# A change to a kernel

A Trainium2 kernel in Tile for eight cores. Each change is traced through the code before it is run; then its result is given, and at the end why.

## The inputs

From the reference program:

~~~python
D_MODEL = 1024
BATCH = 1
SEQ = 1024
DEPTH = 1
N_META = 16
Q_BLOCK = 128
ATT_HEADS = 8
ATT_KV_HEADS = 2
HEAD_DIM = 64
ATT_W = ATT_HEADS * HEAD_DIM
KV_W = ATT_KV_HEADS * HEAD_DIM
IDX_HEADS = 8
IDX_DIM = 64
TOPK_MAX = 256
ROPE_THETA = 10000.0
CONV_W = D_MODEL // 2
CONV_K = 3
D_FF = 256 * ((8 * D_MODEL // 3 + 255) // 256)
LN_EPS = 1e-5
DEEPNORM_ALPHA = (2.0 * DEPTH) ** 0.25
DEEPNORM_BETA = (8.0 * DEPTH) ** -0.25
PROJ_WIDTHS = (ATT_W, KV_W, KV_W, IDX_HEADS * IDX_DIM, IDX_DIM, IDX_HEADS,
               CONV_W, CONV_W, CONV_W, D_MODEL, D_MODEL)
PROJ_W = sum(PROJ_WIDTHS)
kernel_name = "hybrid_dsa_shortconv_macaron_deepnorm"
_drawn_inputs = setup_float32
def setup_float32(seed: int = 0) -> dict:
    key = jax.random.key(0)
    ks = jax.random.split(key, 20)
    f32 = jnp.float32
    def nrm(k, shape, fan_in, scale=1.0):
        return jax.random.normal(k, shape, f32) * (scale * fan_in ** -0.5)
    def gain(k):
        return 1.0 + 0.02 * jax.random.normal(k, (DEPTH, D_MODEL), f32)
    def bias(k):
        return 0.02 * jax.random.normal(k, (DEPTH, D_MODEL), f32)
    beta = DEEPNORM_BETA
    return {
        "x": jax.random.normal(ks[0], (BATCH, SEQ, D_MODEL), f32),
        "meta_tokens": jax.random.normal(ks[1], (N_META, D_MODEL), f32),
        "ffn1_w_gate": nrm(ks[2], (DEPTH, D_MODEL, D_FF), D_MODEL),
        "ffn1_w_up": nrm(ks[3], (DEPTH, D_MODEL, D_FF), D_MODEL),
        "ffn1_w_down": nrm(ks[4], (DEPTH, D_FF, D_MODEL), D_FF, beta),
        "ln1_g": gain(ks[5]),
        "ln1_b": bias(ks[6]),
        "w_in": nrm(ks[7], (DEPTH, D_MODEL, PROJ_W), D_MODEL),
        "conv_w": nrm(ks[8], (DEPTH, CONV_K, CONV_W), CONV_K),
        "w_att_out": nrm(ks[9], (DEPTH, ATT_W, D_MODEL), ATT_W, beta),
        "w_conv_out": nrm(ks[10], (DEPTH, CONV_W, D_MODEL), CONV_W, beta),
        "w_o": nrm(ks[11], (DEPTH, D_MODEL, D_MODEL), D_MODEL, beta),
        "ln2_g": gain(ks[12]),
        "ln2_b": bias(ks[13]),
        "ffn2_w_gate": nrm(ks[14], (DEPTH, D_MODEL, D_FF), D_MODEL),
        "ffn2_w_up": nrm(ks[15], (DEPTH, D_MODEL, D_FF), D_MODEL),
        "ffn2_w_down": nrm(ks[16], (DEPTH, D_FF, D_MODEL), D_FF, beta),
        "ln3_g": gain(ks[17]),
        "ln3_b": bias(ks[18]),
    }
def setup_float32(seed=0):
    import zlib
    import numpy as np
    out = dict(_drawn_inputs(seed))
    spreads = {}
    factors = {'meta_tokens': 6.29,
     'w_att_out': 2.788,
     'ln2_g': 2.864,
     'ln2_b': 2.72,
     'ln3_g': 2.875,
     'ln3_b': 2.903}
    for name, (base, spread) in spreads.items():
        noise = np.random.default_rng([zlib.crc32(name.encode()), seed]).standard_normal(out[name].shape)
        drawn = base * np.exp(spread * noise) if base else spread * noise
        out[name] = __import__('jax').numpy.asarray(drawn.astype(out[name].dtype))
    for name, factor in factors.items():
        out[name] = (out[name] * factor).astype(out[name].dtype)
    return out
def setup_inputs():
    return {k: jnp.asarray(v).astype(jnp.bfloat16) for k, v in setup_float32(0).items()}
~~~

## The kernel

This version passes the check below. Parts that the changes do not touch are left out, as marked.

~~~python
import ml_dtypes
import numpy as np
import concourse.bass as bass
import concourse.tile as tile
from concourse import mybir, dve_ops
from concourse.replica_groups import get_cc_xor_peer_info
A = mybir.AluOpType
AF = mybir.ActivationFunctionType
F32 = mybir.dt.float32
BF16 = mybir.dt.bfloat16
I32 = mybir.dt.int32
X = mybir.AxisListType.X
NM = 16
ALPHA = 2.0 ** 0.25
EPS = 1e-5
FFH = 1408
NEG = -1.0e30
TOPK = 256
CW = 64 + 64 + 4
EXT = 20
EOWN = 18
def input_shard_spec():
    return {
        "ffn1_w_gate": (None, None, "hbm"),
        "ffn1_w_up": (None, None, "hbm"),
        "ffn1_w_down": (None, "hbm", None),
    }
# ... lines 28 to 43 left out
    ident = np.eye(128, dtype=np.float32)
    causal = np.where(np.arange(1024)[None, :] > np.arange(1024)[:, None], NEG, 0.0).astype(ml_dtypes.bfloat16)
    return percore.reshape(8 * 128, CW), meta, ident, causal
def kernel(tc, ins, outs):
    with tc.manual_schedule(engines={mybir.EngineType.PE, mybir.EngineType.Activation, mybir.EngineType.DVE, mybir.EngineType.SP, mybir.EngineType.Pool}):
        _kernel(tc, ins, outs)
def _kernel(tc, ins, outs):
# ... lines 51 to 60 left out
    V, S, P, T = nc.vector, nc.scalar, nc.gpsimd, nc.tensor
# ... lines 62 to 67 left out
    ):
        def big():
            return ps.tile([128, 2, 512], F32, name="b2", tag="b2", bufs=3)
        def small(dt=F32):
            return ps.tile([128, 512 if dt == F32 else 1024], dt, name="b1", tag="b1", bufs=2)
        def warm(n, where=None):
            t = small()[:] if where is None else where()[:, 0, :]
            for _ in range(n):
                T.matmul(t, wz[:, 0:128], wz[:], start=True, stop=True)
        def wslot():
            return wp.tile([128, 4096], BF16, name="w", tag="w")
        wz = cp.tile([128, 512], BF16, name="wz")
        V.memset(wz[:], 0.0)
        warm(7)
        x_own = ap.tile([128, 1024], BF16, name="x_own")
        x_oth = ap.tile([128, 1024], BF16, name="x_oth", tag="scr0")
        x_ext = ap.tile([EXT, 1024], BF16, name="x_ext")
        ident_f = ap.tile([128, 128], F32, name="ident_f")
# ... lines 86 to 95 left out
        def hold(t, trig):
            if trig is not None:
                trig[0](t[0:1, 0:1], trig[1])
        def load_gu(wg, wu, c0, n, trig=None):
            t = wslot()
            hold(t, trig)
            v = t[:, 0:16 * n].rearrange("p (h k f) -> p h k f", h=2, k=8)
            nc.sync.dma_start(out=v[:, 0], in_=wg.rearrange("(k p) f -> p k f", p=128)[:, :, c0:c0 + n])
            nc.sync.dma_start(out=v[:, 1], in_=wu.rearrange("(k p) f -> p k f", p=128)[:, :, c0:c0 + n])
            return v
        def load_rows(w, r0, nr, trig=None):
            t = wslot()
            hold(t, trig)
            v = t[:, 0:nr * 1024].rearrange("p (k f) -> p k f", k=nr)
            nc.sync.dma_start(out=v, in_=w[r0 * 128:(r0 + nr) * 128, :].rearrange("(k p) f -> p k f", p=128))
            return v
        def load_win(c0, n, trig=None):
            t = wslot()
            hold(t, trig)
            v = t[:, 0:8 * n].rearrange("p (k f) -> p k f", k=8)
            nc.sync.dma_start(out=v, in_=w_in[:, :, c0:c0 + n])
            return v
        g1, u1, d1 = ins["ffn1_w_gate"][0], ins["ffn1_w_up"][0], ins["ffn1_w_down"][0]
        f1_gu = [(load_gu(g1, u1, 256 * i, min(256, FFH - 256 * i)), min(256, FFH - 256 * i)) for i in range(6)]
        f1_d = [load_rows(d1, 0, 4), load_rows(d1, 4, 4), load_rows(d1, 8, 3)]
        craw = cp.tile([44, 128], BF16, name="craw")
# ... lines 122 to 124 left out
        percore = cp.tile([128, CW], F32, name="percore")
        nc.sync.dma_start(out=percore[:], in_=percore_d[bass.ds(pid * 128, 128), :])
        metat = cp.tile([16, 128], F32, name="metat")
        nc.sync.dma_start(out=metat[:], in_=meta_d[:, :])
        selA, selB = percore[:, 129:130], percore[:, 130:131]
        rC = percore[:, 0:64]
        rS = percore[:, 64:128]
        w_kv = cp.tile([128, 8, 256], BF16, name="w_kv")
        nc.sync.dma_start(out=w_kv[:], in_=w_in[:, :, 512:768])
        w_ki = cp.tile([128, 8, 72], BF16, name="w_ki")
        nc.sync.dma_start(out=w_ki[:], in_=w_in[:, :, 1280:1352])
        def load_row(name, key):
            t = cp.tile([128, 1024], BF16, name=name, tag=name[0], bufs=2)
            nc.sync.dma_start(out=t[:], in_=ins[key][0:1, :].to_broadcast([128, 1024]))
            return t
        ident = cp.tile([128, 128], BF16, name="ident")
        V.tensor_copy(ident[:], ident_f[:])
        eps4 = cp.tile([128, 1], F32, name="eps4")
        V.memset(eps4[:], 4.0 * EPS)
        dum = cp.tile([128, 1], F32, name="dum")
        S.activation(dum[:], eps4[:], AF.Silu)
        ident4 = cp.tile([128, 4, 128], BF16, name="ident4")
        P.tensor_copy(ident4[:], ident[:].unsqueeze(1).to_broadcast([128, 4, 128]))
        onescol = cp.tile([128, 65], BF16, name="onescol")
        P.memset(onescol[:, 0:64], 0.0)
        P.memset(onescol[:, 64:65], 1.0)
        onesbf = cp.tile([128, 128], BF16, name="onesbf")
        P.memset(onesbf[:], 1.0 / 1024.0)
        pair_rcv = ap.tile([128, 2, 512], BF16, name="pair_rcv")
        pair_rcx = ap.tile([128, 8 * EOWN], BF16, name="pair_rcx")
        kiT = ap.tile([65, 1040], BF16, name="kiT")
        kT = [ap.tile([65, 1040], BF16, name=f"kT{g}") for g in range(2)]
        vall = ap.tile([128, 8, 130], BF16, name="vall")
        P.memset(kT[0][64:65, :], 1.0)
        P.memset(kiT[64:65, :], 0.0)
        qiT = ap.tile([65, 8, 128], BF16, name="qiT")
        P.memset(qiT[64:65, :, :], 0.0)
        P.memset(kT[1][64:65, :], 1.0)
        pair_snd = ap.tile([128, 2, 512], BF16, name="pair_snd", tag="xs")
        pair_snx = ap.tile([128, 8 * EOWN], BF16, name="pair_snx")
        vmsg = ap.tile([128, 2, 65], BF16, name="vmsg")
        P.memset(vmsg[:, :, 64:65], 1.0)
        vmeta = ap.tile([16, 2, 65], BF16, name="vmeta")
        P.memset(vmeta[:, :, 64:65], 1.0)
        ws = ap.tile([128, 32], F32, name="ws")
        for i in range(16):
            P.memset(ws[:, i:i + 1], 2.0 ** -i)
        iota8 = ap.tile([128, 9], F32, name="iota8")
# ... lines 173 to 176 left out
        with tc.collective(replica_groups=groups, shared_outs=shared, sems=7) as cc:
            xT = ap.tile([128, 8, 276], BF16, name="xT", tag="xT")
# ... lines 179 to 189 left out
            hT = ap.tile([128, 11, 276], BF16, name="hT", tag="pt")
            ft = 0
            for (w, n) in f1_gu:
                for j in range(n // 128):
# ... lines 194 to 197 left out
                    sg = ap2.tile([128, 512], BF16, name="sg")
# ... lines 199 to 202 left out
            def wd1(f):
                return f1_d[f // 4][:, f % 4, :]
            def pair_send(dst, src, sem):
                for arm in tc.SwitchCoreId([mybir.EngineType.Pool], n=128):
                    peer = get_cc_xor_peer_info(arm.logical % 128, 1, node_id_4=arm.node_id_4)
                    cc.remote_dma(dst, src, remote_sem=cc.sems[sem], pid=peer.peer_pid, routing_id=peer.peer_routing_id, dma_engine_mask=peer.peer_dma_mask)
                    n = bin(peer.peer_dma_mask).count("1")
                cc.wait_inc(cc.sems[sem], n, acquire=[dst])
# ... lines 211 to 228 left out
            pext = ap.tile([128, 8, EOWN], F32, name="pext")
# ... lines 230 to 232 left out
            ccol = cp.tile([128, 44], F32, name="ccol")
            S.copy(ccol[:], pcc[:, 0:44])
            g1c, b1c, g2c, b2c, cw = (ccol[:, 0:8], ccol[:, 8:16], ccol[:, 16:24], ccol[:, 24:32], ccol[:, 32:44])
            def ln_half(y, st, res, coef, src, h):
                sl = slice(h * 512, (h + 1) * 512)
                V.scalar_tensor_tensor(y[:, sl], res[:, sl], coef, src, op0=A.mult, op1=A.add)
                V.bn_stats(st[:, h, :], y[:, sl])
            def ln_finish(st, tagp):
                mv = ap.tile([128, 2], F32, name=tagp + "mv")
                V.bn_aggr(mv[:], st[:].rearrange("p a b -> p (a b)"))
                sd = ap.tile([128, 1], F32, name=tagp + "sd")
                S.activation(sd[:], mv[:, 1:2], AF.Sqrt, bias=eps4[:])
                rstd = ap.tile([128, 1], F32, name=tagp + "rs")
                V.reciprocal(rstd[:], sd[:])
                return mv[:, 0:1], rstd[:]
# ... lines 248 to 262 left out
            y1 = ap.tile([128, 1024], F32, name="y1", tag="f4b")
            st1 = ap.tile([128, 2, 6], F32, name="st1")
# ... lines 265 to 271 left out
            cpen = ap.tile([128, 1024], BF16, name="cpen", tag="cpen")
# ... lines 273 to 275 left out
            h1T = ap.tile([128, 8, EOWN + 128], BF16, name="h1T")
            ye = ap.tile([128, 8, EOWN], F32, name="ye")
# ... lines 278 to 281 left out
            yeb = ap.tile([128, 8, 2, EOWN], BF16, name="yeb")
# ... lines 283 to 287 left out
            cwd = ap.tile([128, 12, 128], BF16, name="cwd")
            P.tensor_tensor(cwd[:], ident[:].unsqueeze(1).to_broadcast([128, 12, 128]), cw.unsqueeze(2).to_broadcast([128, 12, 128]), op=A.mult)
            stx = ap.tile([128, 2 * EOWN], F32, name="stx")
            S.copy(stx[:], pst[:, 0:2 * EOWN])
            mean_e = stx[:, 0:EOWN]
            var_e = ap.tile([128, EOWN], F32, name="var_e")
# ... lines 294 to 296 left out
            sd_e = ap.tile([128, EOWN], F32, name="sd_e")
            S.activation(sd_e[:], var_e[:], AF.Sqrt, bias=eps4[:])
            rstd_e = ap.tile([128, EOWN], F32, name="rstd_e")
# ... lines 300 to 302 left out
            xn1 = ap.tile([128, 1024], BF16, name="xn1", tag="xn")
# ... lines 304 to 310 left out
            def own(k):
                return h1T[:, k, EOWN:EOWN + 128]
            def gate_mm(pg, w2, q4, js):
                for j in js:
                    for k in range(8):
                        T.matmul(pg[:, j * 128:(j + 1) * 128], w2[q4][:, k, j * 128:(j + 1) * 128], own(k), start=(k == 0), stop=(k == 7))
            def gate_tanh(pg, th, q4):
                S.activation(th[:, q4 * 4:q4 * 4 + 4, :], pg[:].rearrange("p (a b) -> p a b", a=4), AF.Tanh, scale=0.5)
            def gate_half(w2, th, q4):
                pg = small()
                gate_mm(pg, w2, q4, range(4))
                gate_tanh(pg, th, q4)
            pk = big()
            pq = big()
            def proj_k(k):
                T.matmul(pk[:, 0, 0:128], own(k), w_kv[:, k, 0:128], start=(k == 0), stop=False)
                T.matmul(pk[:, 0, 128:200], own(k), w_ki[:, k, :], start=False, stop=(k == 7))
                T.matmul(pk[:, 1, 0:128], own(k), w_kv[:, k, 128:256], start=(k == 0), stop=(k == 7))
            def proj_qi(k):
                T.matmul(pq[:, 0, :], own(k), w_qi[:, k, :], start=(k == 0), stop=(k == 7))
# ... lines 331 to 334 left out
            def rope(E, dst, src, nh, n, C, Sn, nm):
                s3 = src.rearrange("p (h d) -> p h d", h=nh)
                t1 = ap2.tile([128, 4, 64], F32, name=nm + "1", tag="rt1")
                E.tensor_tensor(t1[0:n, 0:nh, :], s3, C.unsqueeze(1).to_broadcast([n, nh, 64]), op=A.mult)
                t2 = ap2.tile([128, 4, 64], F32, name=nm + "2", tag="rt2")
                E.tensor_tensor(t2[0:n, 0:nh, 0:32], s3[:, :, 32:64], Sn[:, 0:32].unsqueeze(1).to_broadcast([n, nh, 32]), op=A.mult)
                E.tensor_tensor(t2[0:n, 0:nh, 32:64], s3[:, :, 0:32], Sn[:, 32:64].unsqueeze(1).to_broadcast([n, nh, 32]), op=A.mult)
                E.tensor_tensor(dst, t1[0:n, 0:nh, :], t2[0:n, 0:nh, :], op=A.add)
            kr = ap.tile([128, 3, 64], BF16, name="kr")
            rope(V, kr[:], pk[:, 0, 0:192], 3, 128, rC, rS, "rt")
            S.copy(vmsg[:, :, 0:64], pk[:, 1, 0:128].rearrange("p (g d) -> p g d", g=2))
            wi = ap.tile([128, 8], BF16, name="wi")
            S.activation(wi[:], pk[:, 0, 192:200], AF.Copy, scale=float(512.0 ** -0.5))
            kmsg = ap.tile([64, 3, 128], BF16, name="kmsg")
            for k in range(4, 8):
                proj_qi(k)
            thv = ap.tile([128, 8, 128], BF16, name="thv", tag="thv")
# ... lines 352 to 356 left out
            V.tensor_copy(kmsg[:, 2, :], tk[0:64, 256:384])
            S.copy(kmsg[:, 0:2, :], tk[0:64, 0:256].rearrange("p (a b) -> p a b", a=2))
            def r8(t):
                return t.rearrange("p (r c) -> p r c", r=8)
            i0 = cc.remote_dma_broadcast_einops(r8(kiT[0:64, 16:1040]), kmsg[:, 2, :], remote_sem=cc.sems[2], repeat="R p f -> S p R f")
            i1 = cc.remote_dma_broadcast_einops(r8(kT[0][0:64, 16:1040]), kmsg[:, 0, :], remote_sem=cc.sems[3], repeat="R p f -> S p R f")
            i2 = cc.remote_dma_broadcast_einops(r8(kT[1][0:64, 16:1040]), kmsg[:, 1, :], remote_sem=cc.sems[4], repeat="R p f -> S p R f")
            i3 = cc.remote_dma_broadcast_einops(vall[:], vmsg[:].rearrange("p g d -> p (g d)"), remote_sem=cc.sems[5], repeat="R p f -> S p R f")
            cc.wait_inc(cc.sems[2], i0, acquire=[kiT[:]])
            cc.wait_inc(cc.sems[3], i1, acquire=[kT[0][:]])
            cc.wait_inc(cc.sems[4], i2, acquire=[kT[1][:]])
            cc.wait_inc(cc.sems[5], i3, acquire=[vall[:]])
            diag = ap.tile([128, 8, 128], BF16, name="diag", tag="diag")
            P.tensor_tensor(diag[:], ident[:].unsqueeze(1).to_broadcast([128, 8, 128]), wi[:].unsqueeze(2).to_broadcast([128, 8, 128]), op=A.mult)
            w_u = load_win(1352, 512, (S.copy, kmsg[0:1, 0, 0:1]))
            w_gc = load_win(2376, 512)
            w_gb = load_win(1864, 512)
            w_co = load_rows(ins["w_conv_out"][0], 0, 4)
            w_ga = [load_win(2888, 512)]
            w_ga.append(load_win(2888 + 512, 512))
            g1r, b1r = load_row("g1r", "ln1_g"), load_row("b1r", "ln1_b")
            g2r, b2r = load_row("g2r", "ln2_g"), load_row("b2r", "ln2_b")
            qir = ap.tile([128, 8, 64], BF16, name="qir")
            for q4 in range(2):
                rope(V, qir[:, q4 * 4:q4 * 4 + 4, :], pq[:, 0, q4 * 256:(q4 + 1) * 256], 4, 128, rC, rS, "rt")
            pm = big()[:, 0, :]
            for (c0, c1, w) in ((0, 128, w_kv[:, :, 0:128]), (128, 192, w_ki[:, :, 0:64]), (192, 320, w_kv[:, :, 128:256])):
                for k in range(8):
                    T.matmul(pm[0:16, c0:c1], h1T[:, k, 0:16], w[:, k, :], start=(k == 0), stop=(k == 7))
            pms = ap.tile([16, 192], F32, name="pms")
            S.copy(pms[:], pm[0:16, 0:192])
            S.copy(vmeta[:, :, 0:64], pm[0:16, 192:320].rearrange("p (g d) -> p g d", g=2))
            km = ap.tile([16, 3, 64], BF16, name="km")
            rope(P, km[:], pms[:], 3, 16, metat[:, 0:64], metat[:, 64:128], "pt")
            gate_mm(pg, w_gv, 0, (1, 2))
            def qi_T(q4, copy):
                tq = small(BF16)
                for j in range(4):
                    T.transpose(tq[0:64, j * 128:(j + 1) * 128], qir[:, q4 * 4 + j, :], ident[:])
                copy(qiT[0:64, q4 * 4:q4 * 4 + 4, :], tq[0:64, 0:512].rearrange("p (h t) -> p h t", h=4))
            qi_T(0, V.tensor_copy)
            gate_mm(pg, w_gv, 0, (3,))
            qi_T(1, S.copy)
            gate_tanh(pg, thv, 0)
            S.activation(thv[:, 0:4, :], thv[:, 0:4, :], AF.Copy, bias=1.0)
            warm(1, big)
            sc = ap.tile([128, 1040], F32, name="sc", tag="f4b")
            mx = ap.tile([128, 8], F32, name="mx")
            psc = {}
            rls = {}
            def score_logits(c, hp):
                pi = big()
                for e in range(2):
                    T.matmul(pi[:, e, :], qiT[:, 2 * hp + e, :], kiT[:, 16 + c * 512:16 + (c + 1) * 512], start=True, stop=True)
                rl = ap2.tile([128, 2, 512], BF16, name="rl", tag="rl", bufs=3)
                if hp % 2:
                    V.tensor_scalar(rl[:], pi[:], 0.0, None, op0=A.max)
                else:
                    S.activation(rl[:], pi[:], AF.Relu)
                rls[c, hp] = rl
            def score_acc(c, hp):
                if hp == 0:
                    psc[c] = small()
                for e in range(2):
                    h = 2 * hp + e
                    T.matmul(psc[c][:], diag[:, h, :], rls[c, hp][:, e, :], start=(h == 0), stop=(h == 7))
            def half_stats(c):
                V.custom_op(dve_ops.TENSOR_TENSOR_REDUCE_ADD_MAX, out=sc[:, 16 + c * 512:16 + (c + 1) * 512], in0=psc[c][:], in1=cpen[:, c * 512:(c + 1) * 512], s0=-3.0e38, s1=1.0, accum_out=mx[:, c:c + 1])
                V.tensor_reduce(mx[:, 4 + c:5 + c], psc[c][:], axis=X, op=A.min)
            seq = [(c, hp) for c in range(2) for hp in range(4)]
            for i in range(3):
                score_logits(*seq[i])
            for i, (c, hp) in enumerate(seq):
# ... lines 430 to 434 left out
                if i == 4:
                    tkm = big()[:].bitcast(BF16)[:, 0, :]
                    for j in range(3):
                        T.transpose(tkm[0:64, j * 16:(j + 1) * 16], km[:, j, :], ident[0:16, 0:16])
                    S.copy(kiT[0:64, 0:16], tkm[0:64, 32:48])
                    S.copy(kT[0][0:64, 0:16], tkm[0:64, 0:16])
                    S.copy(kT[1][0:64, 0:16], tkm[0:64, 16:32])
                if i == 5:
                    pimm = big()
                    for h in range(8):
                        T.matmul(pimm[:, 0, h * 16:(h + 1) * 16], qiT[:, h, :], kiT[:, 0:16], start=True, stop=True)
                    rm = ap.tile([128, 128], BF16, name="rm")
                    S.activation(rm[:], pimm[:, 0, 0:128], AF.Relu)
            for h in range(8):
                T.matmul(pimm[:, 1, 0:16], diag[:, h, :], rm[:, h * 16:(h + 1) * 16], start=(h == 0), stop=(h == 7))
# ... lines 450 to 453 left out
            hi = ap.tile([128, 1], F32, name="hi")
            lo = ap.tile([128, 1], F32, name="lo")
            V.reduce_max(hi[:], mx[:, 0:3], axis=X)
            V.tensor_reduce(lo[:], mx[:, 4:7], axis=X, op=A.min)
            wd = ap.tile([128, 1], F32, name="wd")
# ... lines 459 to 461 left out
            xs = ap.tile([128, 1040], BF16, name="xs", tag="xs")
            junk = ap.tile([128, 1040], BF16, name="junk")
            cnt = ap.tile([128, 1], F32, name="cnt")
            dd = ap.tile([128, 1], F32, name="dd")
            tt = ap.tile([128, 1], F32, name="tt")
            steps = ap.tile([128, 32], F32, name="steps")
# ... lines 468 to 470 left out
            def bisect(first, last):
                for i in range(first, last + 1):
                    V.tensor_scalar(junk[:], xs[:], tt[:], 0.0, op0=A.is_ge, op1=A.add, accum_out=cnt[:])
                    V.tensor_scalar(dd[:], cnt[:], float(TOPK) - 0.5, -0.5, op0=A.is_ge, op1=A.add)
                    V.scalar_tensor_tensor(tt[:], dd[:], steps[:, i:i + 1], tt[:], op0=A.mult, op1=A.add)
            bisect(1, 8)
            cen = ap.tile([128, 1], F32, name="cen")
            V.tensor_tensor(cen[:], lo[:], tt[:], op=A.add)
            V.tensor_scalar(xs[:], sc[:], cen[:], None, op0=A.subtract)
            V.memset(tt[:], 0.0)
            bisect(8, 11)
            top = ap.tile([128, 9], F32, name="top")
            ub = ap.tile([128, 1], F32, name="ub")
            V.scalar_tensor_tensor(ub[:], steps[:, 12:13], 1.0, tt[:], op0=A.mult, op1=A.add)
            V.tensor_scalar(junk[:], xs[:], ub[:], 0.0, op0=A.is_ge, op1=A.add, accum_out=cnt[:])
            lb = ap.tile([128, 1], F32, name="lb")
            V.scalar_tensor_tensor(lb[:], steps[:, 12:13], -1.0625, tt[:], op0=A.mult, op1=A.add)
            V.tensor_tensor(lb[:], lb[:], cen[:], op=A.add)
            zz = ap.tile([128, 1040], F32, name="zz", tag="f4a")
            V.scalar_tensor_tensor(zz[:], junk[:], NEG, sc[:], op0=A.mult, op1=A.add)
            rk = ap.tile([128, 1], F32, name="rk")
            V.tensor_scalar(rk[:], cnt[:], -1.0, float(TOPK), op0=A.mult, op1=A.add)
            V.tensor_scalar(rk[:], rk[:], 9.0, None, op0=A.min)
            V.max(out=top[:, 0:8], in_=zz[:])
            V.tensor_copy(top[:, 8:9], lb[:])
            pick = ap.tile([128, 9], F32, name="pick")
            thr = ap.tile([128, 1], F32, name="thr")
            V.scalar_tensor_tensor(pick[:], iota8[:], rk[:], top[:], op0=A.is_equal, op1=A.mult, accum_out=thr[:])
            V.tensor_tensor(thr[:], thr[:], lb[:], op=A.max)
            pen = ap.tile([128, 1040], BF16, name="pen", tag="cpen")
            V.tensor_scalar(pen[:], sc[:], thr[:], NEG, op0=A.is_lt, op1=A.mult)
            pq = small()
            for k in range(8):
                T.matmul(pq[:], own(k), w_q[:, k, :], start=(k == 0), stop=(k == 7))
            qs = ap.tile([128, 512], F32, name="qs", tag="scr0")
            S.copy(qs[:], pq[:])
            uc = ap.tile([128, 4, 132], BF16, name="uc")
            gb = ap.tile([128, 4, 128], BF16, name="gb")
            for c in range(4):
                puc = big()
                cs = slice(c * 128, (c + 1) * 128)
                for k in range(8):
                    T.matmul(puc[:, 0, 0:132], w_u[:, k, cs], h1T[:, k, 14:146], start=(k == 0), stop=(k == 7))
# ... lines 514 to 517 left out
                uS = ap2.tile([128, 132], F32, name="uS")
                S.copy(uS[:], puc[:, 0, 0:132])
                cS = ap2.tile([128, 132], F32, name="cS")
                S.copy(cS[:], puc[:, 1, 0:132])
                P.tensor_tensor(uc[:, c, :], uS[:], cS[:], op=A.mult)
                S.copy(gb[:, c, :], puc[:, 0, 256:384])
            gate_half(w_gv, thv, 1)
            S.activation(thv[:, 4:8, :], thv[:, 4:8, :], AF.Copy, bias=1.0)
            w_ao = load_rows(ins["w_att_out"][0], 0, 4)
            w_oo = [load_rows(ins["w_o"][0], 0, 4), load_rows(ins["w_o"][0], 4, 4)]
            g2, u2, d2 = ins["ffn2_w_gate"][0], ins["ffn2_w_up"][0], ins["ffn2_w_down"][0]
            lg = wslot()[:].rearrange("p (h c) -> p h c", h=4)
            f2_gu = [load_gu(g2, u2, 256 * i, 256) for i in range(2)]
            halo = ap.tile([128, 4, 2], F32, name="halo")
            P.tensor_scalar(halo[:], uc[:, :, 0:2], selA, None, op0=A.mult)
            halo2 = ap.tile([128, 4, 2], F32, name="halo2")
            P.tensor_scalar(halo2[:], uc[:, :, 2:4], selB, None, op0=A.mult)
            P.tensor_tensor(uc[:, :, 2:4], halo[:], halo2[:], op=A.add)
            cv = ap.tile([128, 4, 128], BF16, name="cv")
            pcv = small()
            for c in range(4):
                for j in range(3):
                    T.matmul(pcv[:, c * 128:(c + 1) * 128], cwd[:, 4 * j + c, :], uc[:, c, 2 + j:130 + j], start=(j == 0), stop=(j == 2))
            cvs = ap2.tile([128, 4, 128], F32, name="cvs", tag="rl", bufs=3)
            S.copy(cvs[:], pcv[:].rearrange("p (a b) -> p a b", a=4))
            P.tensor_tensor(cv[:], cvs[:], gb[:], op=A.mult)
            qr = ap.tile([128, 8, 64], BF16, name="qr")
            for q4 in range(2):
                rope(P, qr[:, q4 * 4:q4 * 4 + 4, :], qs[:, q4 * 256:(q4 + 1) * 256], 4, 128, rC, rS, "pt")
            tha = ap.tile([128, 8, 128], BF16, name="tha", tag="tha")
            gate_half(w_ga, tha, 0)
            yc = ap.tile([128, 8, 128], BF16, name="yc", tag="yc")
            for q4 in range(2):
                py = small()
                for j in range(4):
                    d = q4 * 4 + j
                    for k in range(4):
                        T.matmul(py[:, j * 128:(j + 1) * 128], w_co[:, k, d * 128:(d + 1) * 128], cv[:, k, :], start=(k == 0), stop=(k == 3))
                S.copy(yc[:, q4 * 4:q4 * 4 + 4, :], py[:].rearrange("p (a b) -> p a b", a=4))
            gate_half(w_ga, tha, 1)
            S.activation(dum[:], eps4[:], AF.Exp)
            qT = [ap.tile([65, 4, 128], BF16, name=f"qT{g}") for g in range(2)]
            tq = small(BF16)
            for h in range(8):
                T.transpose(tq[0:64, h * 128:(h + 1) * 128], qr[:, h, :], ident[:])
            for g in range(2):
                S.copy(qT[g][0:64, :, :], tq[0:64, g * 512:(g + 1) * 512].rearrange("p (h t) -> p h t", h=4))
            P.tensor_tensor(thv[:], thv[:], yc[:], op=A.mult)
            pcs = ap.tile([128, 2, 512], F32, name="pcs", tag="xT")
            def conv_out(h):
                pc = small()
                for k in range(8):
                    T.matmul(pc[:], thv[:, k, :], w_oo[k // 4][:, k % 4, h * 512:(h + 1) * 512], start=(k == 0), stop=(k == 7))
                S.copy(pcs[:, h, :], pc[:])
            g3r, b3r = load_row("g3r", "ln3_g"), load_row("b3r", "ln3_b")
            f2_gu += [load_gu(g2, u2, 256 * i, 256) for i in range(2, 5)]
            plm = small()
            for h in range(8):
                T.matmul(plm[:, h * 16:(h + 1) * 16], qT[h // 4][0:64, h % 4, :], kT[h // 4][0:64, 0:16], start=True, stop=True)
            lm = ap.tile([128, 8, 16], F32, name="lm")
            mm = ap.tile([128, 2, 8], F32, name="mm")
            PT = ap.tile([128, 9, 1024], BF16, name="PT", tag="pt")
            attn = ap.tile([128, 8, 64], BF16, name="attn")
            mneg = ap.tile([128, 8], F32, name="mneg")
            pls = {}
            def L(h):
                g, j = h // 4, h % 4
                pl = big()
                for c in range(2):
                    T.matmul(pl[:, c, :], qT[g][0:64, j, :], kT[g][0:64, 16 + c * 512:16 + (c + 1) * 512], start=True, stop=True)
                if g:
                    S.copy(lg[:, j, :], pl[:].rearrange("p a b -> p (a b)"))
                    pls[h] = lg[:, j, :]
                else:
                    pls[h] = pl[:].rearrange("p a b -> p (a b)")
            def rowmax(h):
                V.custom_op(dve_ops.TENSOR_TENSOR_REDUCE_ADD_MAX, out=junk[:, 0:1024], in0=pls[h], in1=pen[:, 16:1040], s0=-3.0e38, s1=1.0, accum_out=mm[:, 1, h:h + 1])
            def diagmax(p):
                hs = slice(2 * p, 2 * p + 2)
                V.tensor_tensor(mneg[:, hs], mm[:, 0, hs], mm[:, 1, hs], op=A.max)
                md = ap2.tile([128, 2, 128], BF16, name="md")
                V.scalar_tensor_tensor(md[:], ident4[:, 0:2, :], -1.0, mneg[:, hs].unsqueeze(2).to_broadcast([128, 2, 128]), op0=A.mult, op1=A.mult)
                return md
            def putmax(p, md):
                g, j = p // 2, 2 * (p % 2)
                pmr = small()
                T.matmul(pmr[0:65, 0:256], onescol[:], md[:].rearrange("p a b -> p (a b)"), start=True, stop=True)
                S.copy(qT[g][64:65, j:j + 2, :], pmr[64:65, 0:256].rearrange("p (a b) -> p a b", a=2))
            def E(p, q):
                g, j = p // 2, 2 * (p % 2)
                qv = qT[g][:, j:j + 2, :].rearrange("p a b -> p (a b)")
                iv = ident4[:, 0:2, :].rearrange("p a b -> p (a b)")
                cols = slice(p * 256, (p + 1) * 256)
                if q == 2:
                    pm_ = small()
                    T.matmul(pm_[0:16, :], kT[g][:, 0:16], qT[g][:].rearrange("p a b -> p (a b)"), start=True, stop=False)
                    T.matmul(pm_[0:16, :], pen[:, 0:16], ident4[:].rearrange("p a b -> p (a b)"), start=False, stop=True)
                    S.activation(PT[0:16, 8, g * 512:(g + 1) * 512], pm_[0:16, :], AF.Exp, scale=0.125)
                    return
                pl = big()
                for e in range(4):
                    c0 = 16 + (4 * q + e) * 128
                    o_ = pl[:, e // 2, (e % 2) * 256:(e % 2) * 256 + 256]
                    T.matmul(o_, kT[g][:, c0:c0 + 128], qv, start=True, stop=False)
                    T.matmul(o_, pen[:, c0:c0 + 128], iv, start=False, stop=True)
                S.activation(PT[:, 4 * q:4 * q + 4, cols], pl[:].rearrange("p a (b c) -> p (a b) c", b=2), AF.Exp, scale=0.125)
            pas = {}
            def PV(p):
                g = p // 2
                if p % 2 == 0:
                    pas[g] = small()
                pav = pas[g][:, 0:260].rearrange("p (h d) -> p h d", h=4)
                for h in (2 * p, 2 * p + 1):
                    for t in range(9):
                        m = 128 if t < 8 else 16
                        vv = vall[:, t, g * 65:(g + 1) * 65] if t < 8 else vmeta[:, g, :]
                        T.matmul(pav[:, h % 4, :], PT[0:m, t, h * 128:(h + 1) * 128], vv, start=(t == 0), stop=(t == 8))
            def PVout(g):
                pav = pas[g][:, 0:260].rearrange("p (h d) -> p h d", h=4)
                rc = ap2.tile([128, 4, 1], F32, name="rc")
                V.reciprocal(rc[:], pav[:, :, 64:65])
                V.tensor_tensor(attn[:, g * 4:g * 4 + 4, :], pav[:, :, 0:64], rc[:].to_broadcast([128, 4, 64]), op=A.mult)
            attT = ap.tile([128, 4, 128], BF16, name="attT")
            def att_T(g):
                ta = small(BF16)
                for c in range(2):
                    T.transpose(ta[:, c * 128:(c + 1) * 128], attn[:, 4 * g + 2 * c:4 * g + 2 * c + 2, :], ident[:])
                V.tensor_copy(attT[:, 2 * g:2 * g + 2, :], ta[:, 0:256].rearrange("p (a b) -> p a b", a=2))
            def att_out(g):
                for q4 in range(2):
                    for j in range(4):
                        d = q4 * 4 + j
                        for k in (2 * g, 2 * g + 1):
                            T.matmul(py[q4][:, 0, j * 128:(j + 1) * 128], w_ao[:, k, d * 128:(d + 1) * 128], attT[:, k, :], start=(k == 0 and j == 0), stop=(k == 3 and j == 3))
            L(4), L(5), L(6)
            conv_out(0)
            L(7), L(0)
            conv_out(1)
            L(1), L(2)
            V.tensor_tensor(lm[:], plm[:, 0:128].rearrange("p (h m) -> p h m", h=8), pen[:, 0:16].unsqueeze(1).to_broadcast([128, 8, 16]), op=A.add)
            V.tensor_reduce(mm[:, 0, :], lm[:], axis=X, op=A.max)
            h1 = ap.tile([128, 1024], F32, name="h1", tag="h1")
            P.tensor_tensor(h1[:], xn1[:], g1r[:], op=A.mult)
            P.tensor_tensor(h1[:], h1[:], b1r[:], op=A.add)
            P.tensor_scalar(h1[:], h1[:], 2.0 * ALPHA, None, op0=A.mult)
            P.tensor_tensor(h1[:], h1[:], pcs[:].rearrange("p a b -> p (a b)"), op=A.add)
            mds = []
            for p in range(4):
                rowmax(2 * p)
                if p == 0:
                    L(3)
                rowmax(2 * p + 1)
                mds.append(diagmax(p))
            warm(6)
            putmax(0, mds[0])
            E(0, 0)
            putmax(1, mds[1])
            E(0, 1)
            E(0, 2), E(1, 0)
            putmax(2, mds[2])
            E(1, 1)
            PV(0)
            E(2, 0)
            putmax(3, mds[3])
            E(2, 1)
            PV(1)
            PVout(0)
            E(3, 0)
            E(2, 2)
            att_T(0)
            E(3, 1)
            S.activation(dum[:], eps4[:], AF.Sqrt)
            PV(2)
            warm(1)
            PV(3)
            PVout(1)
            py = [big(), big()]
            att_out(0)
            att_T(1)
            att_out(1)
            f2_gu.append(load_gu(g2, u2, 256 * 5, 256))
            mg = ap.tile([128, 8, 128], BF16, name="mg", tag="yc")
            for (d0, d1) in ((0, 2), (2, 4), (4, 8)):
                q4, e = d0 // 4, d0 % 4
                V.scalar_tensor_tensor(mg[:, d0:d1, :], tha[:, d0:d1, :], 1.0, py[q4][:, 0, e * 128:(e + d1 - d0) * 128].rearrange("p (a b) -> p a b", b=128), op0=A.add, op1=A.mult)
            po = [big(), big()]
            for (h, ks) in ((0, range(4)), (1, range(4)), (0, range(4, 8)), (1, range(4, 8))):
                for k in ks:
                    T.matmul(po[h][:, 0, :], mg[:, k, :], w_oo[k // 4][:, k % 4, h * 512:(h + 1) * 512], start=(k == 0), stop=(k == 7))
            y2 = ap.tile([128, 1024], F32, name="y2", tag="f4b")
            st2 = ap.tile([128, 2, 6], F32, name="st2")
            for h in range(2):
                ln_half(y2, st2, h1, 1.0, po[h][:, 0, :], h)
            mu2, rstd2 = ln_finish(st2, "l2")
            warm(12)
            S.activation(dum[:], eps4[:], AF.Silu)
            xn2 = ap.tile([128, 1024], BF16, name="xn2", tag="xn")
            h2T = ap.tile([128, 8, 128], BF16, name="h2T", tag="tha")
            normalise_T(y2, mu2, rstd2, lambda d: h2T[:, d, :], xn2, g2c, b2c)
            h2 = ap.tile([128, 1024], F32, name="h2", tag="h1")
            P.tensor_tensor(h2[:], xn2[:], g2r[:], op=A.mult)
            P.tensor_tensor(h2[:], h2[:], b2r[:], op=A.add)
        every = ap.tile([128, 8, 1024], BF16, name="every", tag="pt")
        with tc.collective(replica_groups=groups, shared_outs=[every[:]], sems=4) as cc:
            hT2 = ap.tile([128, 22, 128], BF16, name="hT2", tag="hT2")
            f2_d = []
            for i in range(11):
                w = f2_gu[i]
                pgu = big()
                for h in range(2):
                    for j in range(2):
                        for k in range(8):
                            T.matmul(pgu[:, h, j * 128:(j + 1) * 128], w[:, h, k, j * 128:(j + 1) * 128], h2T[:, k, :], start=(k == 0), stop=(k == 7))
                sg = ap2.tile([128, 512], BF16, name="sg")
                S.activation(sg[:, 0:256], pgu[:, 0, 0:256], AF.Silu)
                V.tensor_tensor(hT2[:, 2 * i:2 * i + 2, :], sg[:, 0:256].rearrange("p (a b) -> p a b", a=2), pgu[:, 1, 0:256].rearrange("p (a b) -> p a b", a=2), op=A.mult)
                while len(f2_gu) + len(f2_d) < min(17, 9 + i + 1):
                    if len(f2_gu) < 11:
                        f2_gu.append(load_gu(g2, u2, 256 * len(f2_gu), 256))
                    else:
                        f2_d.append(load_rows(d2, 4 * len(f2_d), min(4, 22 - 4 * len(f2_d))))
            S.activation(dum[:], eps4[:], AF.Sqrt)
            y3 = ap.tile([128, 1024], F32, name="y3", tag="f4b")
            st3 = ap.tile([128, 4, 6], F32, name="st3")
            for (c0, n) in ((0, 512), (512, 256), (768, 256)):
                dst = big()[:, 0, 0:n]
                for f in range(22):
                    T.matmul(dst, hT2[:, f, :], f2_d[f // 4][:, f % 4, c0:c0 + n], start=(f == 0), stop=(f == 21))
                V.scalar_tensor_tensor(y3[:, c0:c0 + n], h2[:, c0:c0 + n], 2.0 * ALPHA, dst, op0=A.mult, op1=A.add)
                for c in range(c0, c0 + n, 256):
                    V.bn_stats(st3[:, c // 256, :], y3[:, c:c + 256])
            mu3, rstd3 = ln_finish(st3, "l3")
            nmr = ap.tile([128, 1], F32, name="nmr")
            V.scalar_tensor_tensor(nmr[:], mu3, -1.0, rstd3, op0=A.mult, op1=A.mult)
            o = ap.tile([128, 1024], BF16, name="o", tag="yc")
            xn3 = ap.tile([128, 3, 256], BF16, name="xn3")
            def send(c):
                sl = slice(c * 256, (c + 1) * 256)
                for arm in tc.SwitchCoreId([mybir.EngineType.Pool], n=128):
                    r = arm.logical % 8
                    if r:
                        peer = get_cc_xor_peer_info(arm.logical % 128, r, node_id_4=arm.node_id_4)
                        cc.remote_dma(every[:, r, sl], o[:, sl], remote_sem=cc.sems[c], pid=peer.peer_pid, routing_id=peer.peer_routing_id, dma_engine_mask=peer.peer_dma_mask)
                    elif c == 0:
                        cc.wait_entry_barrier(synchronizes=[every[:]])
# ... lines 763 to 783 left out
~~~

## The check

Each version is built for the chip and then run in the instruction-level simulator with its race detector on. The run must end, and the outputs must be finite and agree with the reference within bounds. A version can fail by a data race, a semaphore race, a deadlock, NaN or inf, wrong values, a read of memory that it has not written, or a refusal by the build. The simulator fills memory that was never written with NaN and refuses most reads of bytes that still belong to an earlier tile. Tile gives a tile its slot at its first write; tiles of one tag take their slots in the order in which the code first writes them, while other ready work may be reordered; a deadlock over slots is found when the kernel is built. The race detector takes semaphore waits and drains, with what follows from them, as order. Queue order serves between TensorE's matmuls and transposes, except in the row-tile case below; on another engine it does not order a compute instruction's write after an earlier compute instruction's read, whatever the distance. It also counts as data races, when nothing orders them, two engines on one PSUM bank and 32-partition quadrant, reads included; two matmuls from different row tiles of one tiling mode into one bank and quadrant; and two Pool instructions in which different Q7 cores both read or both write the same 16 partitions, the cores being counted from each operand's start partition. A wait on an engine's compute instruction covers its earlier compute instructions. Most reads of SBUF or PSUM bytes last written under another tensor's name are refused, padding included.

## Change 1, to the kernel above

~~~diff
--- before.py
+++ after.py
@@ -400,6 +400,11 @@
             gate_tanh(pg, thv, 0)
             S.activation(thv[:, 0:4, :], thv[:, 0:4, :], AF.Copy, bias=1.0)
             warm(1, big)
+            qT = [ap.tile([65, 4, 128], BF16, name=f"qT{g}") for g in range(2)]
+            for g in range(2):
+                P.memset(qT[g][64:65, :, :], 0.0)
+            top_b = ap.tile([128, 1], F32, name="top_b")
+            P.memset(top_b[:], 1.0e25)
             sc = ap.tile([128, 1040], F32, name="sc", tag="f4b")
             mx = ap.tile([128, 8], F32, name="mx")
             psc = {}
@@ -504,9 +509,12 @@
                 T.matmul(pq[:], own(k), w_q[:, k, :], start=(k == 0), stop=(k == 7))
             qs = ap.tile([128, 512], F32, name="qs", tag="scr0")
             S.copy(qs[:], pq[:])
+            qr = ap.tile([128, 8, 64], BF16, name="qr")
             uc = ap.tile([128, 4, 132], BF16, name="uc")
             gb = ap.tile([128, 4, 128], BF16, name="gb")
             for c in range(4):
+                if c % 2 == 0:
+                    rope(P, qr[:, c * 2:c * 2 + 4, :], qs[:, c * 128:(c + 2) * 128], 4, 128, rC, rS, "pt")
                 puc = big()
                 cs = slice(c * 128, (c + 1) * 128)
                 for k in range(8):
@@ -541,11 +549,30 @@
             cvs = ap2.tile([128, 4, 128], F32, name="cvs", tag="rl", bufs=3)
             S.copy(cvs[:], pcv[:].rearrange("p (a b) -> p a b", a=4))
             P.tensor_tensor(cv[:], cvs[:], gb[:], op=A.mult)
-            qr = ap.tile([128, 8, 64], BF16, name="qr")
-            for q4 in range(2):
-                rope(P, qr[:, q4 * 4:q4 * 4 + 4, :], qs[:, q4 * 256:(q4 + 1) * 256], 4, 128, rC, rS, "pt")
             tha = ap.tile([128, 8, 128], BF16, name="tha", tag="tha")
+            tq = small(BF16)
+            for h in range(8):
+                T.transpose(tq[0:64, h * 128:(h + 1) * 128], qr[:, h, :], ident[:])
+            for g in range(2):
+                S.copy(qT[g][0:64, :, :], tq[0:64, g * 512:(g + 1) * 512].rearrange("p (h t) -> p h t", h=4))
             gate_half(w_ga, tha, 0)
+            pls = {}
+            def L(h):
+                g, j = h // 4, h % 4
+                pl = big()
+                for c in range(2):
+                    T.matmul(pl[:, c, :], qT[g][:, j, :], kT[g][:, 16 + c * 512:16 + (c + 1) * 512], start=True, stop=True)
+                if g:
+                    pls[h] = lg[:, j, :]
+                elif h == 0:
+                    pls[h] = ap.tile([128, 1024], BF16, name="lg0", tag="diag")[:]
+                elif h < 3:
+                    pls[h] = ap2.tile([128, 1024], BF16, name="lg1", tag="rl", bufs=3)[:]
+                else:
+                    pls[h] = mk[:, 1, :]
+                S.copy(pls[h], pl[:].rearrange("p a b -> p (a b)"))
+            L(4)
+            L(5)
             yc = ap.tile([128, 8, 128], BF16, name="yc", tag="yc")
             for q4 in range(2):
                 py = small()
@@ -554,14 +581,13 @@
                     for k in range(4):
                         T.matmul(py[:, j * 128:(j + 1) * 128], w_co[:, k, d * 128:(d + 1) * 128], cv[:, k, :], start=(k == 0), stop=(k == 3))
                 S.copy(yc[:, q4 * 4:q4 * 4 + 4, :], py[:].rearrange("p (a b) -> p a b", a=4))
+            L(6)
             gate_half(w_ga, tha, 1)
+            L(7)
+            plm = small()
+            for h in range(8):
+                T.matmul(plm[:, h * 16:(h + 1) * 16], qT[h // 4][:, h % 4, :], kT[h // 4][:, 0:16], start=True, stop=True)
             S.activation(dum[:], eps4[:], AF.Exp)
-            qT = [ap.tile([65, 4, 128], BF16, name=f"qT{g}") for g in range(2)]
-            tq = small(BF16)
-            for h in range(8):
-                T.transpose(tq[0:64, h * 128:(h + 1) * 128], qr[:, h, :], ident[:])
-            for g in range(2):
-                S.copy(qT[g][0:64, :, :], tq[0:64, g * 512:(g + 1) * 512].rearrange("p (h t) -> p h t", h=4))
             P.tensor_tensor(thv[:], thv[:], yc[:], op=A.mult)
             pcs = ap.tile([128, 2, 512], F32, name="pcs", tag="xT")
             def conv_out(h):
@@ -571,37 +597,24 @@
                 S.copy(pcs[:, h, :], pc[:])
             g3r, b3r = load_row("g3r", "ln3_g"), load_row("b3r", "ln3_b")
             f2_gu += [load_gu(g2, u2, 256 * i, 256) for i in range(2, 5)]
-            plm = small()
-            for h in range(8):
-                T.matmul(plm[:, h * 16:(h + 1) * 16], qT[h // 4][0:64, h % 4, :], kT[h // 4][0:64, 0:16], start=True, stop=True)
             lm = ap.tile([128, 8, 16], F32, name="lm")
             mm = ap.tile([128, 2, 8], F32, name="mm")
             PT = ap.tile([128, 9, 1024], BF16, name="PT", tag="pt")
             attn = ap.tile([128, 8, 64], BF16, name="attn")
             mneg = ap.tile([128, 8], F32, name="mneg")
-            pls = {}
-            def L(h):
-                g, j = h // 4, h % 4
-                pl = big()
-                for c in range(2):
-                    T.matmul(pl[:, c, :], qT[g][0:64, j, :], kT[g][0:64, 16 + c * 512:16 + (c + 1) * 512], start=True, stop=True)
-                if g:
-                    S.copy(lg[:, j, :], pl[:].rearrange("p a b -> p (a b)"))
-                    pls[h] = lg[:, j, :]
-                else:
-                    pls[h] = pl[:].rearrange("p a b -> p (a b)")
             def rowmax(h):
                 V.custom_op(dve_ops.TENSOR_TENSOR_REDUCE_ADD_MAX, out=junk[:, 0:1024], in0=pls[h], in1=pen[:, 16:1040], s0=-3.0e38, s1=1.0, accum_out=mm[:, 1, h:h + 1])
             def diagmax(p):
                 hs = slice(2 * p, 2 * p + 2)
                 V.tensor_tensor(mneg[:, hs], mm[:, 0, hs], mm[:, 1, hs], op=A.max)
-                md = ap2.tile([128, 2, 128], BF16, name="md")
-                V.scalar_tensor_tensor(md[:], ident4[:, 0:2, :], -1.0, mneg[:, hs].unsqueeze(2).to_broadcast([128, 2, 128]), op0=A.mult, op1=A.mult)
+                md = ap.tile([128, 2, 128], BF16, name=f"md{p}")
+                for e in range(2):
+                    V.tensor_scalar(md[:, e, :], ident[:], mneg[:, 2 * p + e:2 * p + e + 1], -1.0, op0=A.mult, op1=A.mult)
                 return md
-            def putmax(p, md):
+            def putmax(p):
                 g, j = p // 2, 2 * (p % 2)
-                pmr = small()
-                T.matmul(pmr[0:65, 0:256], onescol[:], md[:].rearrange("p a b -> p (a b)"), start=True, stop=True)
+                pmr = misc
+                T.matmul(pmr[0:65, 0:256], onescol[:], mds[p][:].rearrange("p a b -> p (a b)"), start=True, stop=True)
                 S.copy(qT[g][64:65, j:j + 2, :], pmr[64:65, 0:256].rearrange("p (a b) -> p a b", a=2))
             def E(p, q):
                 g, j = p // 2, 2 * (p % 2)
@@ -609,7 +622,7 @@
                 iv = ident4[:, 0:2, :].rearrange("p a b -> p (a b)")
                 cols = slice(p * 256, (p + 1) * 256)
                 if q == 2:
-                    pm_ = small()
+                    pm_ = misc
                     T.matmul(pm_[0:16, :], kT[g][:, 0:16], qT[g][:].rearrange("p a b -> p (a b)"), start=True, stop=False)
                     T.matmul(pm_[0:16, :], pen[:, 0:16], ident4[:].rearrange("p a b -> p (a b)"), start=False, stop=True)
                     S.activation(PT[0:16, 8, g * 512:(g + 1) * 512], pm_[0:16, :], AF.Exp, scale=0.125)
@@ -618,14 +631,13 @@
                 for e in range(4):
                     c0 = 16 + (4 * q + e) * 128
                     o_ = pl[:, e // 2, (e % 2) * 256:(e % 2) * 256 + 256]
-                    T.matmul(o_, kT[g][:, c0:c0 + 128], qv, start=True, stop=False)
-                    T.matmul(o_, pen[:, c0:c0 + 128], iv, start=False, stop=True)
+                    T.matmul(o_, kT[g][:, c0:c0 + 128], qv, start=True, stop=(g == 0))
+                    if g:
+                        T.matmul(o_, pen[:, c0:c0 + 128], iv, start=False, stop=True)
                 S.activation(PT[:, 4 * q:4 * q + 4, cols], pl[:].rearrange("p a (b c) -> p (a b) c", b=2), AF.Exp, scale=0.125)
             pas = {}
             def PV(p):
                 g = p // 2
-                if p % 2 == 0:
-                    pas[g] = small()
                 pav = pas[g][:, 0:260].rearrange("p (h d) -> p h d", h=4)
                 for h in (2 * p, 2 * p + 1):
                     for t in range(9):
@@ -648,58 +660,62 @@
                     for j in range(4):
                         d = q4 * 4 + j
                         for k in (2 * g, 2 * g + 1):
-                            T.matmul(py[q4][:, 0, j * 128:(j + 1) * 128], w_ao[:, k, d * 128:(d + 1) * 128], attT[:, k, :], start=(k == 0 and j == 0), stop=(k == 3 and j == 3))
-            L(4), L(5), L(6)
+                            T.matmul(py[:, q4, j * 128:(j + 1) * 128], w_ao[:, k, d * 128:(d + 1) * 128], attT[:, k, :], start=(k == 2 and j == 0), stop=(k == 1 and j == 3))
+            mk = ap.tile([128, 2, 1024], BF16, name="mk", tag="f4a")
+            L(0), L(1)
             conv_out(0)
-            L(7), L(0)
-            conv_out(1)
-            L(1), L(2)
+            L(2), L(3)
+            tm = small(BF16)
+            for t in range(8):
+                T.transpose(tm[:, t * 128:(t + 1) * 128], pen[:, 16 + t * 128:144 + t * 128], ident[:])
+            S.activation(mk[:, 0, :], tm[:], AF.Relu, bias=top_b[:])
             V.tensor_tensor(lm[:], plm[:, 0:128].rearrange("p (h m) -> p h m", h=8), pen[:, 0:16].unsqueeze(1).to_broadcast([128, 8, 16]), op=A.add)
             V.tensor_reduce(mm[:, 0, :], lm[:], axis=X, op=A.max)
             h1 = ap.tile([128, 1024], F32, name="h1", tag="h1")
             P.tensor_tensor(h1[:], xn1[:], g1r[:], op=A.mult)
             P.tensor_tensor(h1[:], h1[:], b1r[:], op=A.add)
             P.tensor_scalar(h1[:], h1[:], 2.0 * ALPHA, None, op0=A.mult)
+            mds = {}
+            def masked(p):
+                for q in range(2):
+                    pt = PT[:, 4 * q:4 * q + 4, p * 256:(p + 1) * 256].rearrange("p t (h q) -> p t h q", h=2)
+                    mv = mk[:, 0, q * 512:(q + 1) * 512].rearrange("p (t q) -> p t q", t=4).unsqueeze(2).to_broadcast([128, 4, 2, 128])
+                    V.tensor_tensor(pt, pt, mv, op=A.min)
+            for p in (2, 3, 0, 1):
+                rowmax(2 * p)
+                rowmax(2 * p + 1)
+                mds[p] = diagmax(p)
+            misc = small()
+            pas[1] = small()
+            putmax(2)
+            E(2, 0), E(2, 1)
+            putmax(3)
+            E(3, 0), E(3, 1), E(3, 2)
+            PV(2)
+            conv_out(1)
             P.tensor_tensor(h1[:], h1[:], pcs[:].rearrange("p a b -> p (a b)"), op=A.add)
-            mds = []
-            for p in range(4):
-                rowmax(2 * p)
-                if p == 0:
-                    L(3)
-                rowmax(2 * p + 1)
-                mds.append(diagmax(p))
-            warm(6)
-            putmax(0, mds[0])
-            E(0, 0)
-            putmax(1, mds[1])
-            E(0, 1)
-            E(0, 2), E(1, 0)
-            putmax(2, mds[2])
-            E(1, 1)
-            PV(0)
-            E(2, 0)
-            putmax(3, mds[3])
-            E(2, 1)
-            PV(1)
+            putmax(0)
+            E(0, 0), E(0, 1)
+            PV(3)
+            masked(0)
+            PVout(1)
+            putmax(1)
+            E(1, 0), E(1, 1), E(1, 2)
+            S.activation(dum[:], eps4[:], AF.Sqrt)
+            masked(1)
+            att_T(1)
+            py = big()
+            att_out(1)
+            pas[0] = small()
+            PV(0), PV(1)
             PVout(0)
-            E(3, 0)
-            E(2, 2)
             att_T(0)
-            E(3, 1)
-            S.activation(dum[:], eps4[:], AF.Sqrt)
-            PV(2)
-            warm(1)
-            PV(3)
-            PVout(1)
-            py = [big(), big()]
             att_out(0)
-            att_T(1)
-            att_out(1)
             f2_gu.append(load_gu(g2, u2, 256 * 5, 256))
             mg = ap.tile([128, 8, 128], BF16, name="mg", tag="yc")
             for (d0, d1) in ((0, 2), (2, 4), (4, 8)):
                 q4, e = d0 // 4, d0 % 4
-                V.scalar_tensor_tensor(mg[:, d0:d1, :], tha[:, d0:d1, :], 1.0, py[q4][:, 0, e * 128:(e + d1 - d0) * 128].rearrange("p (a b) -> p a b", b=128), op0=A.add, op1=A.mult)
+                V.scalar_tensor_tensor(mg[:, d0:d1, :], tha[:, d0:d1, :], 1.0, py[:, q4, e * 128:(e + d1 - d0) * 128].rearrange("p (a b) -> p a b", b=128), op0=A.add, op1=A.mult)
             po = [big(), big()]
             for (h, ks) in ((0, range(4)), (1, range(4)), (0, range(4, 8)), (1, range(4, 8))):
                 for k in ks:
~~~

### Trace

1. The hunks in order.
- Hunk 1: `qT` is created early, row 64 set to 0.0 by Pool; new `top_b` set to 1.0e25.
- Hunk 2: `qr` moves up ahead of the `c` loop, and its two Pool `rope` calls move into the loop.
- Hunk 3: the q transposes move up (`small(BF16)`, tag b1); `L` now uses 65 rows and always copies to SBUF: `lg`, tag `diag`, tag `rl`, or `mk[:, 1, :]`; `L(4)`, `L(5)` are issued there.
- Hunk 4: `L(6)`, `L(7)` and `plm` (b1) move up.
- Hunk 5: `md` becomes four named tiles built by `tensor_scalar`; `putmax` uses a shared `misc`.
- Hunk 6: `E` uses `misc` for q == 2 and drops the mask matmul for g == 0; `PV` no longer allocates `pas`.
- Hunk 7: `py` is one two-bank tile with start on k == 2; `mk`, `tm`, `masked`, `misc = small()`, `pas[1] = small()` are new; the attention order is rewritten with `conv_out(1)` inside it.
- Hunk 8: `mg` reads `py[:, q4, ...]`.

2. Does row 64 of `qT` have bytes before `L(4)` reads it? `P.memset(qT[g][64:65, :, :], 0.0)` writes all 4 × 128 elements of it, under that name, for both g. `kT` has 1.0 in row 64 over 1040 columns. The added term is 0 × 1, so the logits equal the 64-row ones. `putmax` overwrites row 64 later; `L(0)` to `L(3)` and `plm` precede `putmax(2)` in the code, and Tile tracks the write after read. Closed.

3. Do the moved `rope` calls cover `qr`? At c = 0: `qr[:, 0:4, :]` from `qs[:, 0:256]`. At c = 2: `qr[:, 4:8, :]` from `qs[:, 256:512]`. c = 1 and 3 skip. All eight heads are written before the transposes. `qs` is SBUF, so Pool may read it; the Trainium skill's page "PSUM — Partial Sum Buffer" bars Pool from PSUM only.

4. Do the logits copies fit the slots they borrow? `lg0` is 2048 bytes per partition, as is `diag` (8 × 128 bf16). `lg1` is 2048 bytes, as are `rl` (2 × 512 bf16) and `cvs` (4 × 128 fp32); two of them, heads 1 and 2, fit in three buffers. `mk` is 4096 bytes in tag `f4a`, where `zz` is 4160. `diag` has its last read in the score matmuls, `cvs` in the `cv` product, `zz` in `V.max`; each precedes. Head 3 reads `mk[:, 1, :]`, written by its own `S.copy`.

5. Is the post-exp mask right? `tm[:, t*128 + q]` is `pen[q, 16 + t*128 + key]`, with the key on the partition, the layout of `PT[:, t, ...]`. Relu of 0 + 1e25 is about 1e25; Relu of −1e30 + 1e25 is 0. `min` therefore keeps exp values or gives 0. `masked(p)` covers t = 0..7 for two heads, broadcast over h. Meta keys still get `pen` inside `E(1, 2)`. `masked(0)` and `masked(1)` both precede `PV(0), PV(1)`. Values hold unless an unmasked exponent overflows, which would need a logit hundreds above the kept maximum after scaling; that is not suggested by the inputs.

6. Does the `py` start flag survive the reversed order? `att_out(1)` comes first: q4 = 0, j = 0, k = 2 starts and clears the bank bits; j = 0, k = 3 accumulates; j = 1..3 at k = 2 find clear bits and overwrite. `att_out(0)` then adds k = 0, 1 everywhere, and stop falls on k = 1, j = 3. q4 = 1 is bank 1, the same. The Trainium skill's page on PSUM gives this idiom: `first_mm` once per bank, later column groups overwrite. Closed.

7. Tag b1 has `bufs=2`. Walk it from `plm`: `plm` takes slot A and is held until `lm` reads it on Vector. `conv_out(0)` takes B and frees it at `S.copy(pcs[:, 0, :], ...)`. `tm` takes B and frees it at the Relu. `lm` frees A. `misc` then gets one slot at its first write, `putmax(2)`. `pas[1]` gets the other at its first write, `PV(2)`. Both slots are now held.

8. What comes next on b1? Directly after `PV(2)` stands `conv_out(1)`, whose body does `pc = small()` and eight `T.matmul(pc[:], thv[:, k, :], ...)`. A third live tile in two slots needs `misc` or `pas[1]` to be released. Is either one finished by then?
- `misc` is still used by `putmax(0)`, `putmax(1)` (`pmr = misc`) and `E(1, 2)` (`pm_ = misc`), all after `conv_out(1)`.
- `pas[1]` is still written by `PV(3)` and read by `PVout(1)`, both after `conv_out(1)`.
So `pc` waits for one of these later accesses.

9. Can the later accesses run first? The release of `pas[1]` depends on `PV(3)`, TensorE matmuls that follow `conv_out(1)` on the same queue; that of `misc` depends on `putmax(0)`, `putmax(1)` and the `E(1, 2)` matmuls, also behind it. `kernel` wraps everything in `tc.manual_schedule(engines={PE, Activation, DVE, SP, Pool})`, which names TensorE and ScalarE, so the code's order appears to be kept there. Under that order `pc`'s first matmul waits on work behind itself: a cycle. Were ready work allowed past it, `putmax(0)`, `PV(3)` and `PVout(1)` have no dependence on `pc`, and `PVout(1)` would free a slot. The outcome thus rests on the wrapper, whose meaning is not printed beyond its name.

10. Did the former code ever place a third b1 tile over two held ones in this way? There `putmax` and `E(p, 2)` each took a fresh `small()` freed at the copy or exp, and in the attention order only `pas[g]` stayed held, so a slot was left for `pmr`, `pm_` and `ta`. With `pg` held early, `qi_T(0)` and `qi_T(1)` reuse the other slot in turn. Those counts never reach three held at once. The new `misc` is what removes the spare.

11. Remaining places. Tag b2 has three slots: `py = big()` holds one while no E follows, then `po` takes two; fits. `lg` now takes its `w` slot before the loads `f2_gu` 2 to 4 instead of after; the pool's `bufs` is left out, so no count can be formed. `mds` is a dict with keys 2, 3, 0, 1, all filled before `putmax(2)`. The per-head `tensor_scalar` in `diagmax` reads `mneg` columns as [128, 1] scalars, legal.

12. Weighing. Values, masks and first writes close. The b1 accounting does not: with `misc` and `pas[1]` live, `conv_out(1)` asks for a third slot whose release stands later on TensorE. With the order kept by the manual schedule, the cycle is certain on every run and would be reported at build time as a slot deadlock. The forecast is a deadlock, with the remaining doubt lying in whether the builder may move ready work past `conv_out(1)`.

Verdict before the run: it deadlocks (chance of passing: 15 in 100).

### Result

The version deadlocked.

~~~text
concourse.bass_interp.DeadlockException: Deadlock detected!
Tile b1_1994 (needed by I-1995, InstMatmult from kernel.py::596) is waiting for a slot of tag 'b1' (without tag= or offset=, a tile's tag is its name) of pool 'ps' (bufs=2); all of that tag's slots are held by b1_1927, b1_1928.
Tile w_2259 (needed by I-2260, InstDMACopy from kernel.py::103) is waiting for a slot of tag 'w' (without tag= or offset=, a tile's tag is its name) of pool 'wp' (bufs=9); all of that tag's slots are held by w_1658, w_1660, w_1662, w_1665, w_1668, w_1842, w_1845, w_1848, w_2143.
If the tiles on a line above must be live at the same time, raise bufs= for their tag or give some of them another tag.
Core 0, ins I-1996, InstMatmult from kernel.py::596 deadlocked waiting for instruction I-1995, InstMatmult from kernel.py::596 to start in instruction I-1996
Core 0, ins I-1997, InstMatmult from kernel.py::596 deadlocked waiting for instruction I-1996, InstMatmult from kernel.py::596 to start in instruction I-1997
Core 0, ins I-2003, InstTensorCopy from kernel.py::597 deadlocked waiting for instruction I-2002, InstMatmult from kernel.py::596 to complete in instruction I-2003
Core 0, ins I-2004, InstTensorTensor from kernel.py::696 deadlocked waiting for instruction I-2003, InstTensorCopy from kernel.py::597 to complete in instruction I-2004
Core 0, ins I-2005, InstMatmult from kernel.py::617 deadlocked waiting for instruction I-2002, InstMatmult from
~~~

## Trying a fix

Steps 7 to 9 found it: b1_1994 is `pc` of `conv_out(1)`, first written by I-1995; b1_1927 and b1_1928 are `misc` and `pas[1]`, both used later. The waiting w_2259 appears to follow from the stopped queue. `pc` needs a slot outside b1; tag b2 turns over there.

~~~diff
--- before.py
+++ after.py
@@ -592,8 +592,8 @@
             pcs = ap.tile([128, 2, 512], F32, name="pcs", tag="xT")
             def conv_out(h):
-                pc = small()
+                pc = big()
                 for k in range(8):
-                    T.matmul(pc[:], thv[:, k, :], w_oo[k // 4][:, k % 4, h * 512:(h + 1) * 512], start=(k == 0), stop=(k == 7))
-                S.copy(pcs[:, h, :], pc[:])
+                    T.matmul(pc[:, 0, :], thv[:, k, :], w_oo[k // 4][:, k % 4, h * 512:(h + 1) * 512], start=(k == 0), stop=(k == 7))
+                S.copy(pcs[:, h, :], pc[:, 0, :])
             g3r, b3r = load_row("g3r", "ln3_g"), load_row("b3r", "ln3_b")
             f2_gu += [load_gu(g2, u2, 256 * i, 256) for i in range(2, 5)]
~~~

Each earlier b2 tile has its last access before `conv_out(1)`, so `pc` gets a slot, and PSUM's total is unchanged. In b1, `misc` and `pas[1]` end before `ta`, and `pas[0]` takes the other slot. Once w_ao and w_oo are read, the w loads can proceed. What remains is a fault hidden behind the deadlock, such as a race or an out-of-bound value from the mask after exp; neither is evident in the printed lines. Chance of passing: 85 in 100.

The patched version passed the check.

The pass confirms that moving `pc` out of tag b1 ends the slot cycle, and that the blocked w load needed no edit of its own; the patched version was not run on a chip. The patch cures the fault for the check. Placing `conv_out(1)` before `misc = small()` should also end the cycle; that was not run.

## Why change 1 failed

The rule that decides the case is that a tag with `bufs=2` cannot serve three live tiles when each release stands behind the third tile's first write in kept queue order. It comes from the code and the message, which chains the later matmuls behind the waiting one.

Before the change, `putmax` and `E(p, 2)` each took a `small()` that was freed at the copy or exp, and both `conv_out` calls stood before the first `pas[g]`, so a b1 slot always came free.

On a chip. The build stops while the instructions are being ordered, so no program exists and nothing reaches a chip.

The trace in hindsight. The forecast was right. Steps 7 to 9 decided it.

Step 1 misnumbers the end of the diff: its hunk 6 joins the sixth and seventh hunks, and its hunks 7 and 8 are both in the eighth. Nothing in the forecast rests on this.

Step 9 left open whether ready work may pass `conv_out(1)`; the result settles it, as the later matmuls wait in order. Step 11 could form no count for `w`; the message gives nine slots, and the patched version shows that the reordered loads fit. Step 5's overflow argument rested on a guess about logits, and its bound is wrong: an fp32 exp overflows once its scaled argument passes about 88, not hundreds. That the masked values agree is settled by the patched version's pass.

To carry over. When a change keeps PSUM tiles live over a longer stretch and moves another block that allocates from the same tag into that stretch, count the live tiles against `bufs` at each first write, and check whether each release waits, directly or through another engine, for work that stands behind that write on an in-order engine.
